# A change to a kernel

A Trainium2 kernel in Tile. Each change is traced through the code before it is run; then its result is given, and at the end why.

## The inputs

From the reference program:

~~~python
D_MODEL = 2048
BATCH = 1
SEQ = 256
DEPTH = 1
SB_HEADS = 8
SB_HEAD_DIM = 128
SB_WIDTH = SB_HEADS * SB_HEAD_DIM
Q_BLOCK = 128
S5_WIDTH = 1024
S5_GROUP = 16
S5_GROUPS = S5_WIDTH // S5_GROUP
S5_STATE = 64
ML_HEADS = 4
ML_HEAD_DIM = 256
ML_WIDTH = ML_HEADS * ML_HEAD_DIM
ML_CHUNK = 64
ML_CONV = 4
N_GROUPS = 4
EXPERTS_PER_GROUP = 8
N_EXPERTS = N_GROUPS * EXPERTS_PER_GROUP
TOP_K = 2
EXPERT_FF = 256
EPS = 1e-6
IN_SIZES = (SB_WIDTH, SB_WIDTH, SB_WIDTH,
            S5_WIDTH,
            ML_WIDTH, ML_WIDTH, ML_WIDTH, ML_WIDTH,
            ML_HEADS, ML_HEADS,
            D_MODEL, D_MODEL, D_MODEL)
IN_COLS = sum(IN_SIZES)
kernel_name = "hybrid_sb_s5_mlstm_hmoe_adaln"
~~~

The reference program's inputs, by name, type and shape:

~~~text
x: float32 [1, 256, 2048]
c: float32 [1, 2048]
norm_mix_g: float32 [1, 2048]
norm_moe_g: float32 [1, 2048]
final_g: float32 [2048]
w_ada: float32 [1, 2048, 12288]
b_ada: float32 [1, 12288]
w_in: float32 [1, 2048, 14344]
ml_conv: float32 [1, 4, 2048]
ml_i_bias: float32 [1, 4]
ml_f_bias: float32 [1, 4]
s5_lam_re: float32 [1, 64, 64]
s5_lam_im: float32 [1, 64, 64]
s5_log_dt: float32 [1, 64]
s5_b_re: float32 [1, 64, 64, 16]
s5_b_im: float32 [1, 64, 64, 16]
s5_c_re: float32 [1, 64, 16, 64]
s5_c_im: float32 [1, 64, 16, 64]
s5_d: float32 [1, 1024]
s5_w_glu: float32 [1, 1024, 1024]
p_sb: float32 [1, 1024, 2048]
p_s5: float32 [1, 1024, 2048]
p_ml: float32 [1, 1024, 2048]
w_out: float32 [1, 2048, 2048]
moe_w_group: float32 [1, 2048, 4]
moe_b_group: float32 [1, 4]
moe_w_router: float32 [1, 2048, 32]
moe_b_router: float32 [1, 32]
moe_w1: float32 [1, 32, 2048, 256]
moe_w3: float32 [1, 32, 2048, 256]
moe_w2: float32 [1, 32, 256, 2048]
~~~

## The kernel

This version passes the check below. Parts that the changes do not touch are left out, as marked.

~~~python
import math
from contextlib import ExitStack
import numpy as np
import concourse.bass as bass
import concourse.tile as tile
from concourse import mybir
from concourse._compat import with_exitstack
F32 = mybir.dt.float32
F32R = mybir.dt.float32r
I32 = mybir.dt.int32
AF = mybir.ActivationFunctionType
ALU = mybir.AluOpType
AX = mybir.AxisListType
PSUM = bass.MemoryType.PSUM
P = 128
D = 2048
T = 256
W = 1024
NE = 32
FF = 256
# ... lines 21 to 36 left out
def kernel_body(ctx: ExitStack, tc: tile.TileContext, A, out, dbg=None):
# ... lines 38 to 41 left out
    cp = pool("cp", bufs=1)
    st = pool("st", bufs=3)
    ps = pool("ps", bufs=4, space=PSUM)
    def psum(tag, name):
        return ps.tile([P, 512], F32, tag=tag, name=name)
    cst = cp.tile([P, CONST_COLS], F32, name="cst")
    nc.gpsimd.dma_start(out=cst, in_=A["consts"])
    ident = cst[:, 0:128]
# ... lines 50 to 52 left out
    ones = cst[:, 512:640]
    iota = cst[:, 640:768]
# ... lines 55 to 57 left out
    iota4 = cst[:, 1298:1302]
# ... lines 59 to 69 left out
    gmoe = cp.tile([P, 4, 4], F32, name="gmoe")
# ... lines 71 to 74 left out
    def load_raw(src_ap, shape, name, rp=None, bufs=None):
        raw = (rp or st).tile([P, 2048], F32, tag="raw", bufs=bufs, name=name)
        n = 1
        for s in shape:
            n *= s
        names = "abc"[:len(shape)]
        v = raw[:, :n]
        if len(shape) > 1:
            kw = {names[i]: shape[i] for i in range(len(shape))}
            v = v.rearrange(f"p ({' '.join(names)}) -> p {' '.join(names)}", **kw)
        nc.sync.dma_start(out=v, in_=src_ap)
        return v
    def split(src, shape, name):
        hi = st.tile([P, 1024], F32R, tag="hi", name=name + "h")
        lo = st.tile([P, 1024], F32R, tag="lo", name=name + "l")
        names = "abc"[:len(shape)]
        kw = {names[i]: shape[i] for i in range(len(shape))}
        hv, lv = hi, lo
        if len(shape) > 1:
            pat = f"p ({' '.join(names)}) -> p {' '.join(names)}"
            hv, lv = hi.rearrange(pat, **kw), lo.rearrange(pat, **kw)
        nc.scalar.copy(out=hv, in_=src)
        nc.vector.tensor_tensor(out=lv, in0=src, in1=hv.bitcast(F32), op=ALU.subtract)
        return hv, lv
    def wsplit(src_ap, name):
        raw = load_raw(src_ap, (4, 512), name)
        parts = [split(raw[:, 2 * h:2 * h + 2, :], (2, 512), f"{name}_{h}") for h in range(2)]
        return lambda kk: (parts[kk // 2][0][:, kk % 2], parts[kk // 2][1][:, kk % 2])
    def mm3(o, lhs, rhs, start, stop, **kw):
        nc.tensor.matmul(o, lhsT=lhs[0], rhs=rhs[0], start=start, stop=False, **kw)
        nc.tensor.matmul(o, lhsT=lhs[0], rhs=rhs[1], start=False, stop=False, **kw)
        nc.tensor.matmul(o, lhsT=lhs[1], rhs=rhs[0], start=False, stop=stop, **kw)
# ... lines 107 to 154 left out
    def transpose(o, i, n):
        nc.tensor.transpose(o, i, ident[:n, :n])
    def scoped(name, **kw):
        es = ExitStack()
        return es, es.enter_context(tc.tile_pool(name=name, bufs=1, reuse_waits="tile", **kw))
    dr = pool("dr", bufs=1, space=bass.MemoryType.DRAM)
# ... lines 161 to 163 left out
    modc = cp.tile([P, 6, 16], F32, name="modc")
    G1 = cp.tile([P, 16], F32, name="G1")
    def ada_cols(v, acc, ncols, kcols):
        pt = psum("ms", f"adac{v}_{kcols}")
# ... lines 168 to 187 left out
    def ada_rest():
        for v in (2, 3, 4, 5):
            for half in range(2):
                acc = pbp.tile([P, 1024], F32, tag="acc", bufs=1, name=f"accr{v}_{half}")
                for jr in range(4):
                    for kp in range(2):
                        c0 = v * D + 1024 * half
                        raw = load_raw(A["w_ada"][512 * jr:512 * jr + 512, c0:c0 + 1024]
# ... lines 196 to 211 left out
        for tt in range(2):
            junk = st.tile([P, D], F32, tag="raw", name=f"junk{tt}")
            nc.scalar.activation(junk, x_sb[:, tt, :], AF.Square, accum_out=ss[:, tt:tt + 1])
        nc.scalar.activation(rstd, ss, AF.Sqrt, bias=eps_t, scale=1.0 / D)
        nc.vector.reciprocal(rstd, rstd)
        for tt in range(2):
            nc.vector.tensor_scalar(x_sb[:, tt, :], x_sb[:, tt, :], rstd[:, tt:tt + 1], None, op0=ALU.mult)
    def hT_block(j):
        sl = slice(4 * j, 4 * j + 4)
# ... lines 221 to 223 left out
        for kp in range(2):
            pt = psum("ms", f"xT{j}_{kp}").rearrange("p (k t) -> p k t", k=2)
            for q in range(2):
                kk = 2 * kp + q
# ... lines 228 to 230 left out
            for q in range(2):
                kk = 2 * kp + q
                k = 4 * j + kk
                nc.scalar.activation(h[:, kk, :], pt[:, q, :], AF.Identity, bias=modc[:, 0, k:k + 1],
                                     scale=G1[:, k:k + 1])
        nc.scalar.copy(out=hT[0][:, sl, :], in_=h)
# ... lines 237 to 239 left out
    def s5_params():
# ... lines 241 to 254 left out
        V = nc.vector
        xr, xi = t32(), t32()
        V.tensor_tensor(out=v2(xr), in0=v2(lre), in1=dtb, op=ALU.mult)
        V.tensor_tensor(out=v2(xi), in0=v2(lim), in1=dtb, op=ALU.mult)
# ... lines 259 to 276 left out
        V.tensor_tensor(out=cm1, in0=sh, in1=sh, op=ALU.mult)
# ... lines 278 to 284 left out
        V.tensor_tensor(out=em, in0=em, in1=xc, op=ALU.mult)
        V.tensor_tensor(out=mk, in0=xc, in1=xr, op=ALU.is_equal)
        V.tensor_scalar(em2, er, 1.0, None, op0=ALU.subtract)
        V.tensor_tensor(out=em, in0=em, in1=em2, op=ALU.subtract)
        V.tensor_tensor(out=em, in0=em, in1=mk, op=ALU.mult)
        V.tensor_tensor(out=em, in0=em, in1=em2, op=ALU.add)
        nr, ni, lr = t32(), t32(), t32()
        V.tensor_tensor(out=nr, in0=em, in1=cm1, op=ALU.mult)
        V.tensor_tensor(out=nr, in0=nr, in1=em, op=ALU.add)
        V.tensor_tensor(out=nr, in0=nr, in1=cm1, op=ALU.add)
        V.tensor_tensor(out=ni, in0=er, in1=sn, op=ALU.mult)
        V.tensor_scalar(lr, cm1, 1.0, None, op0=ALU.add)
        V.tensor_tensor(out=lr, in0=lr, in1=er, op=ALU.mult)
        dn, t1, cr, ci = t32(), t32(), t32(), t32()
        V.tensor_tensor(out=dn, in0=lre, in1=lre, op=ALU.mult)
        V.tensor_tensor(out=t1, in0=lim, in1=lim, op=ALU.mult)
        V.tensor_tensor(out=dn, in0=dn, in1=t1, op=ALU.add)
        V.reciprocal(dn, dn)
        V.tensor_tensor(out=cr, in0=nr, in1=lre, op=ALU.mult)
        V.tensor_tensor(out=t1, in0=ni, in1=lim, op=ALU.mult)
        V.tensor_tensor(out=cr, in0=cr, in1=t1, op=ALU.add)
        V.tensor_tensor(out=cr, in0=cr, in1=dn, op=ALU.mult)
        V.tensor_tensor(out=ci, in0=ni, in1=lre, op=ALU.mult)
        V.tensor_tensor(out=t1, in0=nr, in1=lim, op=ALU.mult)
        V.tensor_tensor(out=ci, in0=ci, in1=t1, op=ALU.subtract)
        V.tensor_tensor(out=ci, in0=ci, in1=dn, op=ALU.mult)
        pt = psum("ms", "s5c")
# ... lines 312 to 319 left out
        V.tensor_copy(out=LI, in_=pt[:, 32:64])
        V.tensor_scalar(LIn, pt[:, 32:64], -1.0, None, op0=ALU.mult)
        V.tensor_copy(out=cf, in_=pt[:, 64:128].rearrange("p (r j) -> p r j", r=2))
# ... lines 323 to 334 left out
        for r, (a0, a1, op) in enumerate(((0, 1, ALU.subtract), (1, 0, ALU.add))):
            V.tensor_tensor(out=ta, in0=br, in1=cb(a0), op=ALU.mult)
            V.tensor_tensor(out=tb, in0=bi, in1=cb(a1), op=ALU.mult)
            for g in range(2):
                sl = slice(64 * g, 64 * g + 64)
# ... lines 340 to 352 left out
        for r, nm in enumerate(("s5_c_re", "s5_c_im")):
# ... lines 354 to 367 left out
        pt = psum("ms", "stgT")
        transpose(pt[:, :72], stg, 72)
        tapd = cp.tile([P, 72], F32, name="tapd")
        V.tensor_copy(out=tapd, in_=pt[:, :72])
        s5["tap"] = tapd[:, :64].rearrange("p (w c) -> p w c", w=4)
        s5["d"] = tapd[:, 64:72]
    def ev_copy(dst, c0, scale=None):
# ... lines 375 to 400 left out
    def s5_run():
# ... lines 402 to 405 left out
        V = nc.vector
        for tb in range(T // TB):
# ... lines 408 to 410 left out
            for r in range(2):
                for u4 in range(2):
                    bank = [psum("ms", f"bub{tb}_{r}_{u4}_{q}").rearrange("p (u t) -> p u t", u=4)
                            for q in range(4)]
                    for uu in range(4):
                        ut = 4 * u4 + uu
                        for q in range(4):
                            sl = slice(32 * q, 32 * q + 32)
# ... lines 419 to 423 left out
            for t in range(TB):
                cur = bu[:, :, :, t]
# ... lines 426 to 440 left out
            for u4 in range(2):
                pt = psum("ms", f"yc{tb}_{u4}").rearrange("p (u t) -> p u t", u=4)
                for uu in range(4):
                    ut = 4 * u4 + uu
                    for q in range(4):
                        sl = slice(32 * q, 32 * q + 32)
# ... lines 447 to 457 left out
        nc.scalar.copy(out=ygs[0], in_=yg)
        V.tensor_tensor(out=ygs[1], in0=yg, in1=ygs[0].bitcast(F32), op=ALU.subtract)
# ... lines 460 to 473 left out
    def gates_chunk():
# ... lines 475 to 479 left out
        wh = p1.tile([P, 16, 8], F32R, name="wifh")
        wl = p1.tile([P, 16, 8], F32R, name="wifl")
        nc.scalar.copy(out=wh, in_=wif)
        nc.vector.tensor_tensor(out=wl, in0=wif, in1=wh.bitcast(F32), op=ALU.subtract)
        bias8 = cp.tile([8, 1], F32, name="bias8")
        nc.gpsimd.dma_start(out=bias8[0:4], in_=A["ml_i_bias"].rearrange("(p o) -> p o", o=1))
        nc.gpsimd.dma_start(out=bias8[4:8], in_=A["ml_f_bias"].rearrange("(p o) -> p o", o=1))
        pt = psum("ms", "gif")
        for k in range(16):
            mm3(pt[:8, :T], (wh[:, k, :], wl[:, k, :]), (hT[0][:, k, :], hT[1][:, k, :]), k == 0, k == 15)
# ... lines 490 to 496 stand in the diff
        nc.scalar.activation(e4, f4, AF.Abs)
        nc.scalar.activation(e4, e4, AF.Exp, scale=-1.0)
        nc.scalar.activation(e4, e4, AF.Ln, bias=ones[:4, 0:1])
        V.scalar_tensor_tensor(f4, f4, 0.0, e4, op0=ALU.min, op1=ALU.subtract)
        on4 = cp.tile([4, T], F32, name="on4")
        nc.gpsimd.memset(on4, 1.0)
        V.tensor_tensor_scan(e4, on4, f4, 0.0, op0=ALU.mult, op1=ALU.add)
        F4 = e4
        a4 = i4
        V.tensor_tensor(out=a4, in0=i4, in1=F4, op=ALU.subtract)
        M4 = p1.tile([4, T], F32, name="M4")
        V.tensor_tensor_scan(M4, on4, a4, 0.0, op0=ALU.mult, op1=ALU.max)
        em4 = F4
        V.tensor_tensor(out=em4, in0=F4, in1=M4, op=ALU.add)
        nc.scalar.activation(em4, em4, AF.Exp, scale=-1.0)
# ... lines 512 to 515 left out
        V.tensor_copy(out=acol, in_=pa[:, :8].rearrange("p (s h) -> p s h", s=2))
# ... lines 517 to 524 left out
        V = nc.vector
# ... lines 526 to 532 left out
        nc.scalar.activation(E, E, AF.Exp, scale=-1.0)
# ... lines 534 to 544 left out
    def mlstm_out(h, hh, S, v_sb, o_sb, rec4, yd):
        V = nc.vector
        pn = psum("ms", f"num{h}").rearrange("p (v t) -> p v t", v=2)
        for vt in range(2):
            c0 = 256 * hh + 128 * vt
            for s in range(2):
                o, t0, t1 = SEG[s]
                nc.tensor.matmul(pn[:, vt, t0:t1], lhsT=v_sb[:, s, c0:c0 + 128], rhs=S[:, o:o + t1 - t0],
                                 start=(s == 0), stop=(s == 1))
        pr = psum("ms", f"rb{h}")
        nc.tensor.matmul(pr[:, :T], lhsT=sel4[:, h, :], rhs=rec4, start=True, stop=True)
        y = p1.tile([P, 2, T], F32, tag="mly", name=f"mly{h}")
# ... lines 557 to 563 stand in the diff
        nc.scalar.activation(r4, den_ps[:4, :T], AF.Abs)
        V.tensor_tensor(out=r4, in0=r4, in1=ml["em4"], op=ALU.max)
        V.reciprocal(r4, r4)
        return r4
    def sb_head(h, hh, qt, kt, v_sb, yd):
        V = nc.vector
        pz = psum("ms", f"z{h}")
        for s in range(2):
            o, t0, t1 = SEG[s]
            nc.tensor.matmul(pz[:, o:o + t1 - t0], lhsT=kt[:, hh, 128 * s:128 * s + 128], rhs=qt[:, hh, t0:t1],
# ... lines 574 to 577 left out
        nc.scalar.activation(l, l, AF.Exp, scale=-1.0)
        nc.scalar.activation(l, l, AF.Ln, bias=ones[:, 0:1])
        sp = p1.tile([P, 384], F32, tag="sbs", bufs=2, name=f"sbs{h}")
        V.scalar_tensor_tensor(sp, z, 0.0, l, op0=ALU.max, op1=ALU.add)
        V.scalar_tensor_tensor(l, z, 0.0, l, op0=ALU.min, op1=ALU.subtract)
        for o in (0, 256):
            V.tensor_tensor(out=sp[:, o:o + 128], in0=sp[:, o:o + 128], in1=lt, op=ALU.mult)
        pr = psum("ms", f"rest{h}")
        nc.tensor.matmul(pr[:, 0:256], lhsT=gt, rhs=sp[:, 0:256], start=True, stop=False)
        nc.tensor.matmul(pr[:, 128:256], lhsT=ones, rhs=sp[:, 256:384], start=False, stop=True)
        nc.tensor.matmul(pr[:, 256:384], lhsT=gt, rhs=sp[:, 256:384], start=True, stop=True)
        V.tensor_tensor(out=l, in0=l, in1=pr[:, :384], op=ALU.subtract)
        nc.scalar.activation(l, l, AF.Exp)
        for o in (0, 256):
            V.tensor_tensor(out=l[:, o:o + 128], in0=l[:, o:o + 128], in1=lt, op=ALU.mult)
        py = psum("ms", f"sy{h}")
        for s in range(2):
            o, t0, t1 = SEG[s]
            nc.tensor.matmul(py[:, t0:t1], lhsT=v_sb[:, s, 128 * hh:128 * hh + 128], rhs=l[:, o:o + t1 - t0],
# ... lines 597 to 603 stand in the diff
    mlq0 = {}
    def qk_tile(nm, i):
        mlq0[nm, i] = p1.tile([P, 4, T], F32, tag=f"{nm[-1]}{i}", name=f"{nm}{i}")
        return mlq0[nm, i]
    early = [ChanChunk(f"u{i}", rows4(w_in, COL["u"] + 512 * i), 16, hT, "mm", ev_copy(u_sb, 4 * i))
# ... lines 609 to 618 left out
    for _ in s5g:
# ... lines 620 to 648 left out
        for nm, t in (("mlq", mq), ("mlk", mk)):
# ... lines 650 to 655 left out
        for hh in range(2):
# ... lines 657 to 660 left out
        for hh in range(2):
            mlstm_out(2 * i + hh, hh, SS[hh], mv, mo, rec4, ymld)
    for i in range(2):
        sq, sk = qk_tile("sbq", i), qk_tile("sbk", i)
        for nm, t, sc in (("sbq", sq, 128.0 ** -0.5), ("sbk", sk, None)):
# ... lines 666 to 668 left out
        for hh in range(4):
# ... lines 670 to 679 left out
    def yload(nm, yd):
        y = ytiles(nm)
        raw = load_raw(yd, (8, T), nm + "r")
        nc.scalar.copy(out=y[0], in_=raw)
# ... lines 684 to 687 left out
        for c4 in range(4):
# ... lines 689 to 711 left out
    for _ in s5r:
# ... lines 713 to 716 left out
        for c4 in range(2):
# ... lines 718 to 720 left out
    for _ in adag:
# ... lines 722 to 724 left out
    mh = [cp.tile([P, 16, T], F32R, tag=f"H{i}", name=f"mh{i}") for i in range(2)]
    for c4 in range(4):
        sl = slice(4 * c4, 4 * c4 + 4)
        nc.scalar.copy(out=mh[0][:, sl, :], in_=mT[:, sl, :])
        nc.vector.tensor_tensor(out=mh[1][:, sl, :], in0=mT[:, sl, :], in1=mh[0][:, sl, :].bitcast(F32),
                                op=ALU.subtract)
# ... lines 731 to 762 stand in the diff
        nc.scalar.activation(r, r, AF.Sqrt, bias=eps_t, scale=1.0 / D)
# ... lines 764 to 812 stand in the diff
        mx = sm([P, 2], nm + "mx")
        V.tensor_reduce(out=mx, in_=src, axis=AX.X, op=ALU.max)
        oh = sm([P, 2, n], nm + "oh")
        mn = sm([P, 2], nm + "mn")
        V.tensor_tensor(out=oh, in0=src, in1=mx[:, :, None].to_broadcast([P, 2, n]), op=ALU.is_equal)
        V.scalar_tensor_tensor(oh, oh, -100.0, iot[:, None, :].to_broadcast([P, 2, n]), op0=ALU.mult, op1=ALU.add)
        V.tensor_reduce(out=mn, in_=oh, axis=AX.X, op=ALU.min)
        V.tensor_tensor(out=oh, in0=oh, in1=mn[:, :, None].to_broadcast([P, 2, n]), op=ALU.is_equal)
        return mx, oh
    gm, oh = first_max(G, 4, iota4, "g")
    prk = psum("ms", "rank")
# ... lines 824 to 849 stand in the diff
    gw = sm([P, 2], "gw")
    V.tensor_reduce(out=gw, in_=ex, axis=AX.X, op=ALU.add)
    V.reciprocal(gw, gw)
    eg4 = sm([P, 2, 8, 4], "eg4")
    V.tensor_tensor(out=eg4, in0=E.rearrange("p t g e -> p t e g"),
                    in1=oh[:, :, None, :].to_broadcast([P, 2, 8, 4]), op=ALU.mult)
    eg = sm([P, 2, 8], "eg")
    V.tensor_reduce(out=eg, in_=eg4, axis=AX.X, op=ALU.add)
# ... lines 858 to 862 left out
    V.tensor_tensor(out=dd, in0=v2, in1=v1, op=ALU.subtract)
    nc.scalar.activation(dd, dd, AF.Exp)
    w1t = sm([P, 2], "w1t")
    V.tensor_scalar(w1t, dd, 1.0, None, op0=ALU.add)
    V.reciprocal(w1t, w1t)
    V.tensor_tensor(out=w1t, in0=w1t, in1=gw, op=ALU.mult)
    V.tensor_tensor(out=dd, in0=dd, in1=w1t, op=ALU.mult)
    V.tensor_tensor(out=oh1, in0=oh1, in1=w1t[:, :, None].to_broadcast([P, 2, 8]), op=ALU.mult)
# ... lines 871 to 917 stand in the diff
        parts = [split(raw[:, :, 2 * h:2 * h + 2, :].rearrange("p w k f -> p k w f"), (2, 2, 256),
                       f"w13_{e}_{j}_{h}") for h in range(2)]
# ... lines 920 to 934 stand in the diff
        pt = psum("ms", f"hT{e}")
        for f in range(2):
            transpose(pt[:, 128 * f:128 * f + 128], s1[:, 128 * f:128 * f + 128], P)
        hh = [pd.tile([P, 2, 128], F32R, tag=f"hh{i}", bufs=2, name=f"hh{i}_{e}") for i in range(2)]
# ... lines 939 to 1053 stand in the diff
    s5_log_dt=(64,), s5_b_re=(64, 64, 16), s5_b_im=(64, 64, 16), s5_c_re=(64, 16, 64), s5_c_im=(64, 16, 64),
    s5_d=(W,), s5_w_glu=(W, W), p_sb=(W, D), p_s5=(W, D), p_ml=(W, D), w_out=(D, D), moe_w_group=(D, 4),
    moe_b_group=(4,), moe_w_router=(D, 32), moe_b_router=(32,), moe_w1=(NE, D, FF), moe_w3=(NE, D, FF),
    moe_w2=(NE, FF, D))
def kernel(**inputs):
    import concourse.bacc as bacc
# ... lines 1060 to 1072 left out
~~~

## The check

Each version is built for the chip and then run in the instruction-level simulator with its race detector on. The run must end, and the outputs must be finite and agree with the reference within bounds. A version can fail by a data race, a semaphore race, a deadlock, NaN or inf, wrong values, a read of memory that it has not written, or a refusal by the build. The simulator fills memory that was never written with NaN and refuses most reads of bytes that still belong to an earlier tile. Tile gives a tile its slot at its first write; tiles of one tag take their slots in the order in which the code first writes them, while other ready work may be reordered; a deadlock over slots is found when the kernel is built.

## Change 1, to the kernel above

~~~diff
--- before.py
+++ after.py
@@ -490,7 +490,7 @@
         g8 = p1.tile([8, T], F32, name="g8")
         nc.scalar.activation(g8, pt[:8, :T], AF.Identity, bias=bias8)
         f4 = p1.tile([4, T], F32, tag="f4", name="f4")
-        nc.sync.dma_start(out=f4, in_=g8[4:8, :])
+        nc.gpsimd.dma_start(out=f4, in_=g8[4:8, :])
         i4 = g8[0:4, :]
         V = nc.vector
         e4 = p1.tile([4, T], F32, name="e4")
@@ -557,7 +557,7 @@
         for vt in range(2):
             V.tensor_tensor(out=y[:, vt, :], in0=o_sb[:, 2 * hh + vt, :], in1=pr[:, :T], op=ALU.mult)
         V.tensor_tensor(out=y, in0=y, in1=pn, op=ALU.mult)
-        nc.sync.dma_start(out=yd[:, 2 * h:2 * h + 2, :], in_=y)
+        nc.gpsimd.dma_start(out=yd[:, 2 * h:2 * h + 2, :], in_=y)
     def mlstm_rec(den_ps):
         V = nc.vector
         r4 = p1.tile([4, T], F32, tag="f4", name="r4")
@@ -597,7 +597,7 @@
                              start=(s == 0), stop=(s == 1))
         y = p1.tile([P, T], F32, tag="sby", bufs=2, name=f"sby{h}")
         nc.scalar.copy(out=y, in_=py[:, :T])
-        nc.sync.dma_start(out=yd[:, h, :], in_=y)
+        nc.gpsimd.dma_start(out=yd[:, h, :], in_=y)
     w_in = A["w_in"]
     u_sb = pbp.tile([P, 8, T], F32, tag="u", name="u_sb")
     s5g = s5_params()
@@ -731,32 +731,68 @@
     p2s.close()
     pu.close()
     pb.close()
+    V = nc.vector
     pd = pool("pd", bufs=1, reuse_waits="tile")
     x1 = pd.tile([P, 2, D], F32, name="x1")
     nc.sync.dma_start(out=x1, in_=A["x"].rearrange("(t p) d -> p t d", p=P))
-    def bcast_rows(v, dst):
-        for j in range(4):
-            dg = pd.tile([P, 128, 4], F32, tag="dg", name=f"dg{v}{j}")
-            nc.vector.tensor_tensor(out=dg, in0=ident[:, :, None].to_broadcast([P, 128, 4]),
-                                    in1=modc[:, v, None, 4 * j:4 * j + 4].to_broadcast([P, 128, 4]), op=ALU.mult)
-            pt = psum("ms", f"bc{v}{j}")
-            nc.tensor.matmul(pt, lhsT=ones, rhs=dg.rearrange("p q k -> p (q k)"), start=True, stop=True)
-            nc.scalar.copy(out=dst[:, 512 * j:512 * j + 512], in_=pt)
-    gb = pd.tile([P, D], F32, tag="gb", name="g1b")
-    bcast_rows(2, gb)
+    grow = dr.tile([2, D], F32, name="grow")
+    def gate_row(i, v):
+        nc.gpsimd.dma_start(out=grow[i].rearrange("(j q k) -> q j k", q=P, k=4),
+                            in_=modc[:, v, :].rearrange("p (j k) -> p j k", k=4))
+        dst = pd.tile([P, D], F32, tag="gb", name=f"gb{v}")
+        nc.gpsimd.dma_start(out=dst, in_=grow[i].rearrange("(o c) -> o c", o=1).to_broadcast([P, D]))
+        return dst
+    gb1 = gate_row(0, 2)
+    wr = pd.tile([P, 16, 36], F32, name="wr")
+    for nm, n, o in (("moe_w_group", 4, 0), ("moe_w_router", 32, 4)):
+        wt = pd.tile([P, 4, 4 * n], F32, tag="jk", bufs=2, name=f"{nm}_t")
+        nc.gpsimd.dma_start(out=wt, in_=A[nm].rearrange("(j p k) c -> p j (k c)", p=P, k=4))
+        nc.gpsimd.tensor_copy(out=wr[:, :, o:o + n], in_=wt.rearrange("p j (k c) -> p (j k) c", k=4))
+    rb = pd.tile([1, 36], F32, name="rb")
+    nc.gpsimd.dma_start(out=rb[:, 0:4], in_=A["moe_b_group"].rearrange("(o c) -> o c", o=1))
+    nc.gpsimd.dma_start(out=rb[:, 4:36], in_=A["moe_b_router"].rearrange("(o c) -> o c", o=1))
+    G2 = cp.tile([P, 16], F32, name="G2")
+    V.scalar_tensor_tensor(G2, modc[:, 4, :], 1.0, gmoe.rearrange("p j k -> p (j k)"), op0=ALU.add, op1=ALU.mult)
+    wg = pd.tile([P, 16, 36], F32, name="wg")
+    V.tensor_tensor(out=wg, in0=wr, in1=G2[:, :, None].to_broadcast([P, 16, 36]), op=ALU.mult)
     ssp = cp.tile([P, 2, 4], F32, name="ssp")
-    jk = pd.tile([P, 512], F32, tag="jk", bufs=2, name="jk0")
+    L2 = pd.tile([P, 36], F32, name="L2")
+    def shift_logits():
+        pt = psum("ms", "l2r")
+        for k in range(16):
+            nc.tensor.matmul(pt[:1, :36], lhsT=modc[:, 3, k:k + 1], rhs=wr[:, k, :], start=(k == 0), stop=(k == 15))
+        row = pd.tile([1, 36], F32, name="l2row")
+        V.tensor_tensor(out=row, in0=pt[:1, :36], in1=rb, op=ALU.add)
+        pt = psum("ms", "l2b")
+        nc.tensor.matmul(pt[:, :36], lhsT=ones[0:1, :], rhs=row, start=True, stop=True)
+        V.tensor_copy(out=L2, in_=pt[:, :36])
+    L1 = pd.tile([P, 2, 36], F32, name="L1")
     def ev_out(c4):
         def f(tt, b):
             sl = slice(512 * c4, 512 * c4 + 512)
             tmp = pd.tile([P, 512], F32, tag="jk", bufs=2, name=f"ot{c4}{tt}")
-            nc.vector.tensor_tensor(out=tmp, in0=b, in1=gb[:, sl], op=ALU.mult)
-            nc.vector.tensor_tensor(out=x1[:, tt, sl], in0=x1[:, tt, sl], in1=tmp, op=ALU.add)
-            nc.scalar.activation(tmp, x1[:, tt, sl], AF.Square, accum_out=ssp[:, tt, c4:c4 + 1])
+            V.tensor_tensor(out=tmp, in0=b, in1=gb1[:, sl], op=ALU.mult)
+            V.tensor_tensor(out=x1[:, tt, sl], in0=x1[:, tt, sl], in1=tmp, op=ALU.add)
+            sq = pd.tile([P, 512], F32, tag="sq", name=f"sq1_{c4}{tt}")
+            nc.scalar.activation(sq, x1[:, tt, sl], AF.Square, accum_out=ssp[:, tt, c4:c4 + 1])
+            pt = psum("ms", f"x1T{c4}{tt}").rearrange("p (k t) -> p k t", k=4)
+            for kk in range(4):
+                transpose(pt[:, kk, :], x1[:, tt, 512 * c4 + kk:512 * c4 + 512:4], P)
+            xt = pd.tile([P, 4, 128], F32, tag="x1T", bufs=2, name=f"x1Ts{c4}{tt}")
+            V.tensor_copy(out=xt, in_=pt)
+            pt = psum("ms", f"logits{c4}{tt}")
+            for kk in range(4):
+                nc.tensor.matmul(pt[:, :36], lhsT=xt[:, kk, :], rhs=wg[:, 4 * c4 + kk, :], start=(kk == 0),
+                                 stop=(kk == 3))
+            if c4 == 0:
+                V.tensor_copy(out=L1[:, tt, :], in_=pt[:, :36])
+            else:
+                V.tensor_tensor(out=L1[:, tt, :], in0=L1[:, tt, :], in1=pt[:, :36], op=ALU.add)
+            if c4 == 0 and tt == 1:
+                shift_logits()
         return f
     for c4 in range(4):
         TokChunk(f"wo{c4}", rows_kp(A["w_out"], 512 * c4), 16, mh, "mm", ev_out(c4)).run()
-    V = nc.vector
     def rstd_of(ssparts, nm):
         r = cp.tile([P, 2], F32, name=nm)
         V.tensor_reduce(out=r, in_=ssparts, axis=AX.X, op=ALU.add)
@@ -764,49 +800,13 @@
         V.reciprocal(r, r)
         return r
     r2 = rstd_of(ssp, "r2")
-    G2 = cp.tile([P, 16], F32, name="G2")
-    V.scalar_tensor_tensor(G2, modc[:, 4, :], 1.0, gmoe.rearrange("p j k -> p (j k)"), op0=ALU.add, op1=ALU.mult)
-    xnt = [pd.tile([P, D], F32, tag="XG1", bufs=3, name=f"xn2_{i}") for i in range(2)]
-    xs = [cp.tile([P, 2, D], F32R, tag=f"H{i}", name=f"xs{i}") for i in range(2)]
-    for tt in range(2):
-        V.tensor_scalar(xnt[tt], x1[:, tt, :], r2[:, tt:tt + 1], None, op0=ALU.mult)
-    h2t = [pd.tile([P, 8, T], F32, tag="XG0", bufs=3, name=f"h2T{i}") for i in range(2)]
-    for j in range(4):
-        for kp in range(2):
-            pt = psum("ms", f"h2p{j}{kp}").rearrange("p (k t) -> p k t", k=2)
-            for q in range(2):
-                kk = 2 * kp + q
-                for tt in range(2):
-                    transpose(pt[:, q, tt * 128:tt * 128 + 128], xnt[tt][:, 512 * j + kk:512 * j + 512:4], P)
-            for q in range(2):
-                k = 4 * j + 2 * kp + q
-                if q == 0:
-                    nc.scalar.activation(h2t[k // 8][:, k % 8, :], pt[:, q, :], AF.Identity, bias=modc[:, 3, k:k + 1],
-                                         scale=G2[:, k:k + 1])
-                else:
-                    V.tensor_scalar(h2t[k // 8][:, k % 8, :], pt[:, q, :], G2[:, k:k + 1], modc[:, 3, k:k + 1], op0=ALU.mult,
-                                    op1=ALU.add)
-    wr = pd.tile([P, 16, 36], F32, name="wr")
-    for nm, n, o in (("moe_w_group", 4, 0), ("moe_w_router", 32, 4)):
-        wt = pd.tile([P, 4, 4 * n], F32, tag="jk", bufs=2, name=f"{nm}_t")
-        nc.gpsimd.dma_start(out=wt, in_=A[nm].rearrange("(j p k) c -> p j (k c)", p=P, k=4))
-        nc.gpsimd.tensor_copy(out=wr[:, :, o:o + n], in_=wt.rearrange("p j (k c) -> p (j k) c", k=4))
-    rb = pd.tile([P, 36], F32, name="rb")
-    nc.gpsimd.dma_start(out=rb[:, 0:4], in_=A["moe_b_group"].rearrange("(o c) -> o c", o=1).to_broadcast([P, 4]))
-    nc.gpsimd.dma_start(out=rb[:, 4:36], in_=A["moe_b_router"].rearrange("(o c) -> o c", o=1).to_broadcast([P, 32]))
-    pl = psum("ms", "logits")
-    for tt in range(2):
-        for k in range(16):
-            nc.tensor.matmul(pl[:, 36 * tt:36 * tt + 36], lhsT=h2t[k // 8][:, k % 8, 128 * tt:128 * tt + 128], rhs=wr[:, k, :],
-                             start=(k == 0), stop=(k == 15))
-    for tt in range(2):
-        nc.scalar.copy(out=xs[0][:, tt, :], in_=xnt[tt])
-        V.tensor_tensor(out=xs[1][:, tt, :], in0=xnt[tt], in1=xs[0][:, tt, :].bitcast(F32), op=ALU.subtract)
+    gb2 = gate_row(1, 5)
     def sm(shape, nm):
         return pd.tile(shape, F32, name=nm)
     lg = sm([P, 2, 36], "lg")
-    V.tensor_tensor(out=lg, in0=pl[:, :72].rearrange("p (t c) -> p t c", t=2),
-                    in1=rb[:, None, :].to_broadcast([P, 2, 36]), op=ALU.add)
+    for tt in range(2):
+        V.scalar_tensor_tensor(lg[:, tt, :], L1[:, tt, :], r2[:, tt:tt + 1], L2, op0=ALU.mult,
+                               op1=ALU.add)
     G = lg[:, :, 0:4]
     E = lg[:, :, 4:36].rearrange("p t (g e) -> p t g e", g=4)
     def first_max(src, n, iot, nm):
@@ -824,26 +824,50 @@
     nc.tensor.matmul(prk[:, 0:4], lhsT=lt, rhs=oh[:, 0, :], start=True, stop=True)
     nc.tensor.matmul(prk[:, 4:8], lhsT=ones, rhs=oh[:, 0, :], start=True, stop=False)
     nc.tensor.matmul(prk[:, 4:8], lhsT=lt, rhs=oh[:, 1, :], start=False, stop=True)
+    xs = [cp.tile([P, 2, D], F32R, tag=f"H{i}", name=f"xs{i}") for i in range(2)]
+    def xs_piece(tt, c):
+        sl = slice(1024 * c, 1024 * c + 1024)
+        nc.scalar.activation(xs[0][:, tt, sl], x1[:, tt, sl], AF.Copy, scale=r2[:, tt:tt + 1])
+        V.scalar_tensor_tensor(xs[1][:, tt, sl], x1[:, tt, sl], r2[:, tt:tt + 1], xs[0][:, tt, sl].bitcast(F32),
+                               op0=ALU.mult, op1=ALU.subtract)
+    xs_piece(0, 0)
     rk4 = sm([P, 2, 4], "rk4")
     V.tensor_tensor(out=rk4, in0=prk[:, :8].rearrange("p (t g) -> p t g", t=2), in1=oh, op=ALU.mult)
     rank = sm([P, 2], "rank_t")
     V.tensor_reduce(out=rank, in_=rk4, axis=AX.X, op=ALU.add)
     sel = pd.tile([P, 2, 4, 128], F32R, name="sel")
-    for tt in range(2):
-        for g in range(4):
+    def sel_group(g):
+        for tt in range(2):
             V.tensor_scalar(sel[:, tt, g, :], iota, rank[:, tt:tt + 1], oh[:, tt, g:g + 1], op0=ALU.is_equal,
                             op1=ALU.mult)
-    cnt_ps = psum("ms", "cnt")
-    for tt in range(2):
-        nc.tensor.matmul(cnt_ps[:1, 0:4], lhsT=ones[:, 0:1], rhs=oh[:, tt, :], start=(tt == 0), stop=(tt == 1))
-    big = pd.tile([1, 4], F32, name="big")
-    cnt2 = pd.tile([1, 2], F32, name="cnt2")
-    V.tensor_reduce(out=cnt2[:, 0:1], in_=cnt_ps[:1, 0:4], axis=AX.X, op=ALU.max)
-    V.tensor_scalar(big, cnt_ps[:1, 0:4], 128.5, 8.0, op0=ALU.is_ge, op1=ALU.mult)
-    V.tensor_tensor(out=big, in0=big, in1=iota4[:1], op=ALU.mult)
-    V.tensor_reduce(out=cnt2[:, 1:2], in_=big, axis=AX.X, op=ALU.max)
-    cnti = pd.tile([1, 2], I32, name="cnti")
-    V.tensor_copy(out=cnti, in_=cnt2)
+    sel_group(0)
+    xs_piece(1, 0)
+    xs_piece(0, 1)
+    xs_piece(1, 1)
+    def gather(g):
+        XG = [pd.tile([P, 16, P], F32R, tag=f"XG{i}", bufs=2, name=f"XG{i}_{g}") for i in range(2)]
+        for j in range(4):
+            pt = psum("ms", f"xg{g}{j}").rearrange("p (k s) -> p k s", k=4)
+            for kk in range(4):
+                for i in range(2):
+                    for tt in range(2):
+                        nc.tensor.matmul(pt[:, kk, :], lhsT=xs[i][:, tt, 512 * j + kk:512 * j + 512:4],
+                                         rhs=sel[:, tt, g, :], start=(i == 0 and tt == 0),
+                                         stop=(i == 1 and tt == 1))
+            h = pd.tile([P, 4, P], F32, tag="x1T", bufs=2, name=f"hg{g}{j}")
+            for kk in range(4):
+                k = 4 * j + kk
+                if kk % 2 == 0:
+                    nc.scalar.activation(h[:, kk, :], pt[:, kk, :], AF.Identity, bias=modc[:, 3, k:k + 1],
+                                         scale=G2[:, k:k + 1])
+                else:
+                    V.tensor_scalar(h[:, kk, :], pt[:, kk, :], G2[:, k:k + 1], modc[:, 3, k:k + 1], op0=ALU.mult,
+                                    op1=ALU.add)
+            xh, xl = (XG[i][:, 4 * j:4 * j + 4, :] for i in range(2))
+            nc.scalar.copy(out=xh, in_=h)
+            V.tensor_tensor(out=xl, in0=h, in1=xh.bitcast(F32), op=ALU.subtract)
+        return XG
+    XG = gather(0)
     ex = sm([P, 2, 4], "ex")
     V.tensor_tensor(out=ex, in0=G, in1=gm[:, :, None].to_broadcast([P, 2, 4]), op=ALU.subtract)
     nc.scalar.activation(ex, ex, AF.Exp)
@@ -871,47 +895,41 @@
     V.tensor_tensor(out=oh2, in0=oh2, in1=dd[:, :, None].to_broadcast([P, 2, 8]), op=ALU.mult)
     within = sm([P, 2, 8], "within")
     V.tensor_tensor(out=within, in0=oh1, in1=oh2, op=ALU.add)
-    selT = pd.tile([P, 4, T], F32R, name="selT")
     gg = pd.tile([P, 4, 8], F32, name="gg")
-    pg = psum("ms", "gg")
-    for g in range(4):
+    def slot_gates(g):
+        pg = psum("ms", f"gg{g}")
         for tt in range(2):
-            nc.tensor.matmul(pg[:, 8 * g:8 * g + 8], lhsT=sel[:, tt, g, :].bitcast(F32), rhs=within[:, tt, :],
+            nc.tensor.matmul(pg[:, :8], lhsT=sel[:, tt, g, :].bitcast(F32), rhs=within[:, tt, :],
                              start=(tt == 0), stop=(tt == 1))
-    V.tensor_copy(out=gg, in_=pg[:, :32].rearrange("p (g e) -> p g e", g=4))
-    for g2 in range(2):
-        pt = psum("ms", f"selT{g2}").rearrange("p (g t) -> p g t", g=2)
-        for gi in range(2):
-            for tt in range(2):
-                transpose(pt[:, gi, 128 * tt:128 * tt + 128], sel[:, tt, 2 * g2 + gi, :].bitcast(F32), P)
-        nc.scalar.copy(out=selT[:, 2 * g2:2 * g2 + 2, :], in_=pt)
-    def gather(pr):
-        XG = [[None, None], [None, None]]
-        for j in range(4):
-            if j % 2 == 0:
-                for i in range(2):
-                    XG[i][j // 2] = pd.tile([P, 8, T], F32R, tag=f"XG{i}", bufs=3, name=f"XG{i}_{pr}_{j}")
-            for kp in range(2):
-                pt = psum("ms", f"xg{pr}{j}{kp}").rearrange("p (k s) -> p k s", k=2)
-                for q in range(2):
-                    kk = 2 * kp + q
-                    for i in range(2):
-                        for tt in range(2):
-                            nc.tensor.matmul(pt[:, q, :], lhsT=xs[i][:, tt, 512 * j + kk:512 * j + 512:4],
-                                             rhs=sel[:, tt, 2 * pr:2 * pr + 2, :].rearrange("p g s -> p (g s)"),
-                                             start=(i == 0 and tt == 0), stop=(i == 1 and tt == 1))
-                h = pd.tile([P, 2, T], F32, tag="hg", bufs=2, name=f"hg{pr}{j}{kp}")
-                k0 = 4 * j + 2 * kp
-                for q in range(2):
-                    k = k0 + q
-                    nc.scalar.activation(h[:, q, :], pt[:, q, :], AF.Identity, bias=modc[:, 3, k:k + 1],
-                                         scale=G2[:, k:k + 1])
-                xh, xl = (XG[i][k0 // 8][:, k0 % 8:k0 % 8 + 2, :] for i in range(2))
-                nc.scalar.copy(out=xh, in_=h)
-                V.tensor_tensor(out=xl, in0=h, in1=xh.bitcast(F32), op=ALU.subtract)
-        return XG
+        V.tensor_copy(out=gg[:, g, :], in_=pg[:, :8])
+    def sel_T(g):
+        pt = psum("ms", f"selT{g}")
+        for tt in range(2):
+            transpose(pt[:, 128 * tt:128 * tt + 128], sel[:, tt, g, :].bitcast(F32), P)
+        o = pd.tile([P, T], F32R, tag="selT", bufs=2, name=f"selTs{g}")
+        nc.scalar.copy(out=o, in_=pt[:, :T])
+        return o
+    slot_gates(0)
+    for g in range(1, 4):
+        sel_group(g)
+    cnt_ps = psum("ms", "cnt")
+    for tt in range(2):
+        nc.tensor.matmul(cnt_ps[:1, 0:4], lhsT=ones[:, 0:1], rhs=oh[:, tt, :], start=(tt == 0), stop=(tt == 1))
+    big = pd.tile([1, 4], F32, name="big")
+    cnt2 = pd.tile([1, 2], F32, name="cnt2")
+    V.tensor_reduce(out=cnt2[:, 0:1], in_=cnt_ps[:1, 0:4], axis=AX.X, op=ALU.max)
+    V.tensor_scalar(big, cnt_ps[:1, 0:4], 128.5, 8.0, op0=ALU.is_ge, op1=ALU.mult)
+    V.tensor_tensor(out=big, in0=big, in1=iota4[:1], op=ALU.mult)
+    V.tensor_reduce(out=cnt2[:, 1:2], in_=big, axis=AX.X, op=ALU.max)
+    cnti = pd.tile([1, 2], I32, name="cnti")
+    V.tensor_copy(out=cnti, in_=cnt2)
+    nraw = [0]
+    def moe_raw(name):
+        nraw[0] += 1
+        rp = st if nraw[0] % 5 in (0, 2, 4) else pd
+        return rp.tile([P, 2048], F32, tag="raw", bufs=3 if rp is st else 2, name=name)
     def moe_w13(e, j):
-        raw = st.tile([P, 2048], F32, tag="raw", name=f"w13_{e}_{j}").rearrange("p (w k f) -> p w k f", w=2, k=4)
+        raw = moe_raw(f"w13_{e}_{j}").rearrange("p (w k f) -> p w k f", w=2, k=4)
         for wi, nm in enumerate(("moe_w1", "moe_w3")):
             nc.sync.dma_start(out=raw[:, wi], in_=A[nm][e, 512 * j:512 * j + 512, :]
                               .rearrange("(p k) f -> p k f", k=4))
@@ -920,15 +938,14 @@
         def get(kk):
             return tuple(parts[kk // 2][i][:, kk % 2].rearrange("p w f -> p (w f)") for i in range(2))
         return get
-    def expert(e, XG, gi, py):
+    def expert_in(e, XG):
         g, el = divmod(e, 8)
         ph = psum("ms", f"h{e}")
         for j in range(4):
             w = moe_w13(e, j)
             for kk in range(4):
                 k = 4 * j + kk
-                sl = slice(128 * gi, 128 * gi + 128)
-                mm3(ph, (XG[0][k // 8][:, k % 8, sl], XG[1][k // 8][:, k % 8, sl]), w(kk), k == 0, k == 15)
+                mm3(ph, (XG[0][:, k, :], XG[1][:, k, :]), w(kk), k == 0, k == 15)
         s1 = pd.tile([P, FF], F32, tag="s1", bufs=2, name=f"s1_{e}")
         nc.scalar.activation(s1, ph[:, :FF], AF.Silu)
         V.scalar_tensor_tensor(s1, ph[:, FF:], gg[:, g, el:el + 1], s1, op0=ALU.mult, op1=ALU.mult)
@@ -939,115 +956,153 @@
         pv = pt[:, :256].rearrange("p (f s) -> p f s", f=2)
         nc.scalar.copy(out=hh[0], in_=pv)
         V.tensor_tensor(out=hh[1], in0=pv, in1=hh[0].bitcast(F32), op=ALU.subtract)
+        return hh
+    def expert_out(e, hh, py):
+        el = e % 8
+        w = []
         for f in range(2):
-            raw = load_raw(A["moe_w2"][e, 128 * f:128 * f + 128, :], (2048,), f"w2_{e}_{f}")
+            raw = moe_raw(f"w2_{e}_{f}")
+            nc.sync.dma_start(out=raw, in_=A["moe_w2"][e, 128 * f:128 * f + 128, :])
+            w.append(raw)
+        for f in range(2):
             for half in range(2):
-                wh, wl = split(raw[:, 1024 * half:1024 * half + 1024], (1024,), f"w2s_{e}_{f}_{half}")
+                wh, wl = split(w[f][:, 1024 * half:1024 * half + 1024], (1024,), f"w2s_{e}_{f}_{half}")
                 for c in range(2):
                     sl = slice(512 * c, 512 * c + 512)
                     mm3(py[2 * half + c], (hh[0][:, f], hh[1][:, f]), (wh[:, sl], wl[:, sl]),
                         el == 0 and f == 0, el == 7 and f == 1)
-    gb2 = pd.tile([P, D], F32, tag="gb", name="g2b")
-    bcast_rows(5, gb2)
-    ss2 = cp.tile([P, 2, 4], F32, name="ss2")
-    def combine(lhs, rhs, nm):
+    def last_out(e, hh, py):
+        w = []
+        for half in range(2):
+            raw = moe_raw(f"w2_{e}_{half}").rearrange("p (f c) -> p f c", f=2)
+            nc.sync.dma_start(out=raw, in_=A["moe_w2"][e, :, 1024 * half:1024 * half + 1024]
+                              .rearrange("(f p) c -> p f c", p=P))
+            w.append(raw)
+        for c in range(4):
+            sl = slice(512 * (c % 2), 512 * (c % 2) + 512)
+            wh, wl = split(w[c // 2][:, :, sl], (2, 512), f"w2s_{e}_{c}")
+            for f in range(2):
+                mm3(py[c], (hh[0][:, f], hh[1][:, f]), (wh[:, f], wl[:, f]), False, f == 1)
+    def evac(yh, g, py, c):
+        sl = slice(512 * c, 512 * c + 512)
+        t = pd.tile([P, 512], F32, tag="jk", bufs=2, name=f"yt{g}_{c}")
+        V.tensor_tensor(out=t, in0=py[c], in1=gb2[:, sl], op=ALU.mult)
+        nc.scalar.copy(out=yh[0][:, sl], in_=t)
+        V.tensor_tensor(out=yh[1][:, sl], in0=t, in1=yh[0][:, sl].bitcast(F32), op=ALU.subtract)
+    def combine(lhs, rhs, nm, c, after=None):
+        sl = slice(512 * c, 512 * c + 512)
         for tt in range(2):
+            pt = psum("ms", f"sc{nm}{tt}{c}")
+            for i, r in enumerate(rhs):
+                nc.tensor.matmul(pt, lhsT=lhs[:, 128 * tt:128 * tt + 128], rhs=r[:, sl],
+                                 start=(i == 0), stop=(i == len(rhs) - 1))
+            V.tensor_tensor(out=x1[:, tt, sl], in0=x1[:, tt, sl], in1=pt, op=ALU.add)
+            if after is not None:
+                after(c, tt, sl)
+    def overflow():
+        load = dict(min_val=0, skip_runtime_bounds_check_because="counted in the kernel")
+        _, (nmax,) = nc.values_load_multi_w_load_instructions(cnti[0:1, 0:1], max_val=T, **load)
+        with tc.If(nmax > 128):
+            _, (e0,) = nc.values_load_multi_w_load_instructions(cnti[0:1, 1:2], engines=[mybir.EngineType.SP],
+                                                                max_val=24, **load)
+            rk2 = pd.tile([P, 2], F32, name="rk2")
+            V.tensor_scalar(rk2, rank, 128.0, None, op0=ALU.subtract)
+            so = pd.tile([P, 2, 128], F32R, tag="x1T", bufs=2, name="so")
+            for tt in range(2):
+                V.tensor_scalar(so[:, tt, :], iota, rk2[:, tt:tt + 1], None, op0=ALU.is_equal)
+            soT = pd.tile([P, T], F32, tag="x1T", bufs=2, name="soT")
+            pt = psum("ms", "soTp")
+            for tt in range(2):
+                transpose(pt[:, 128 * tt:128 * tt + 128], so[:, tt, :].bitcast(F32), P)
+            nc.scalar.copy(out=soT, in_=pt[:, :T])
+            go = pd.tile([P, 8], F32, name="go")
+            pt = psum("ms", "gop")
+            for tt in range(2):
+                nc.tensor.matmul(pt[:, :8], lhsT=so[:, tt, :].bitcast(F32), rhs=within[:, tt, :], start=(tt == 0),
+                                 stop=(tt == 1))
+            V.tensor_copy(out=go, in_=pt[:, :8])
+            xo = pd.tile([P, 16, P], F32, tag="XG0", bufs=2, name="xo")
+            for k in range(16):
+                c0 = 512 * (k // 4) + k % 4
+                pt = psum("ms", f"xo{k}")
+                for i in range(2):
+                    for tt in range(2):
+                        nc.tensor.matmul(pt[:, :128], lhsT=xs[i][:, tt, c0:c0 + 509:4], rhs=so[:, tt, :],
+                                         start=(i == 0 and tt == 0), stop=(i == 1 and tt == 1))
+                nc.scalar.activation(xo[:, k, :], pt[:, :128], AF.Identity, bias=modc[:, 3, k:k + 1],
+                                     scale=G2[:, k:k + 1])
+            py2 = [psum("mm", f"yo{c}") for c in range(4)]
+            for el in range(8):
+                ph = psum("ms", f"ho{el}")
+                for j in range(4):
+                    raw = st.tile([P, 2048], F32, tag="raw", name=f"o13_{el}_{j}")
+                    rv = raw.rearrange("p (w k f) -> p w k f", w=2, k=4)
+                    for wi, nm in enumerate(("moe_w1", "moe_w3")):
+                        nc.sync.dma_start(out=rv[:, wi], in_=A[nm][bass.ds(e0 + el, 1), 512 * j:512 * j + 512, :]
+                                          .rearrange("o (p k) f -> p (o k) f", k=4))
+                    for kk in range(4):
+                        k = 4 * j + kk
+                        nc.tensor.matmul(ph, lhsT=xo[:, k, :], rhs=rv[:, :, kk, :], start=(k == 0), stop=(k == 15))
+                s1 = pd.tile([P, FF], F32, tag="s1", bufs=2, name=f"so1_{el}")
+                nc.scalar.activation(s1, ph[:, :FF], AF.Silu)
+                V.scalar_tensor_tensor(s1, ph[:, FF:], go[:, el:el + 1], s1, op0=ALU.mult, op1=ALU.mult)
+                pt = psum("ms", f"hoT{el}")
+                for f in range(2):
+                    transpose(pt[:, 128 * f:128 * f + 128], s1[:, 128 * f:128 * f + 128], P)
+                ho = pd.tile([P, 2, P], F32, tag="hh0", bufs=2, name=f"ho_{el}")
+                nc.scalar.copy(out=ho, in_=pt[:, :T].rearrange("p (f s) -> p f s", f=2))
+                for f in range(2):
+                    raw = st.tile([P, 2048], F32, tag="raw", name=f"o2_{el}_{f}")
+                    nc.sync.dma_start(out=raw, in_=A["moe_w2"][bass.ds(e0 + el, 1), 128 * f:128 * f + 128, :]
+                                      .rearrange("o p n -> p (o n)"))
+                    for c in range(4):
+                        nc.tensor.matmul(py2[c], lhsT=ho[:, f, :], rhs=raw[:, 512 * c:512 * c + 512],
+                                         start=(el == 0 and f == 0), stop=(el == 7 and f == 1))
+            yo = pd.tile([P, D], F32, tag="XG1", bufs=2, name="yo")
             for c in range(4):
-                sl = slice(512 * c, 512 * c + 512)
-                pt = psum("ms", f"sc{nm}{tt}{c}")
-                for i, r in enumerate(rhs):
-                    nc.tensor.matmul(pt, lhsT=lhs[:, 128 * tt:128 * tt + 128], rhs=r[:, sl],
-                                     start=(i == 0), stop=(i == len(rhs) - 1))
-                tmp = pd.tile([P, 512], F32, tag="jk", bufs=2, name=f"sct{nm}{tt}{c}")
-                V.tensor_tensor(out=tmp, in0=pt, in1=gb2[:, sl], op=ALU.mult)
-                V.tensor_tensor(out=x1[:, tt, sl], in0=x1[:, tt, sl], in1=tmp, op=ALU.add)
-    XG = None
+                V.tensor_tensor(out=yo[:, 512 * c:512 * c + 512], in0=py2[c], in1=gb2[:, 512 * c:512 * c + 512],
+                                op=ALU.mult)
+            for c in range(4):
+                combine(soT, [yo], "o", c)
+    pend = None
     for g in range(4):
-        if g % 2 == 0:
-            XG = gather(g // 2)
         py = [psum("mm", f"y{g}_{c}") for c in range(4)]
+        cur, XGn = XG, None
         for el in range(8):
-            expert(8 * g + el, XG, g % 2, py)
-        yh = [pd.tile([P, D], F32R, tag=f"Y{i}", name=f"yh{i}_{g}") for i in range(2)]
-        for c in range(4):
-            sl = slice(512 * c, 512 * c + 512)
-            nc.scalar.copy(out=yh[0][:, sl], in_=py[c])
-            V.tensor_tensor(out=yh[1][:, sl], in0=py[c], in1=yh[0][:, sl].bitcast(F32), op=ALU.subtract)
+            e = 8 * g + el
+            hh = expert_in(e, cur)
+            (last_out if e == NE - 1 else expert_out)(e, hh, py)
+            if el == 0 and pend is not None:
+                sT = sel_T(g - 1)
+                for c in range(4):
+                    combine(sT, pend, str(g - 1), c)
+            if el == 4 and g < 3:
+                slot_gates(g + 1)
+                XG = gather(g + 1)
         if g < 3:
-            combine(selT[:, g, :], yh, str(g))
-    load = dict(min_val=0, skip_runtime_bounds_check_because="counted in the kernel")
-    _, (nmax,) = nc.values_load_multi_w_load_instructions(cnti[0:1, 0:1], max_val=T, **load)
-    with tc.If(nmax > 128):
-        _, (e0,) = nc.values_load_multi_w_load_instructions(cnti[0:1, 1:2], engines=[mybir.EngineType.SP],
-                                                            max_val=24, **load)
-        rk2 = pd.tile([P, 2], F32, name="rk2")
-        V.tensor_scalar(rk2, rank, 128.0, None, op0=ALU.subtract)
-        so = pd.tile([P, 2, 128], F32R, tag="hg", bufs=2, name="so")
-        for tt in range(2):
-            V.tensor_scalar(so[:, tt, :], iota, rk2[:, tt:tt + 1], None, op0=ALU.is_equal)
-        soT = pd.tile([P, T], F32, tag="hg", bufs=2, name="soT")
-        pt = psum("ms", "soTp")
-        for tt in range(2):
-            transpose(pt[:, 128 * tt:128 * tt + 128], so[:, tt, :].bitcast(F32), P)
-        nc.scalar.copy(out=soT, in_=pt[:, :T])
-        go = pd.tile([P, 8], F32, name="go")
-        pt = psum("ms", "gop")
-        for tt in range(2):
-            nc.tensor.matmul(pt[:, :8], lhsT=so[:, tt, :].bitcast(F32), rhs=within[:, tt, :], start=(tt == 0),
-                             stop=(tt == 1))
-        V.tensor_copy(out=go, in_=pt[:, :8])
-        xo = pd.tile([P, 16, P], F32, tag="XG0", bufs=3, name="xo")
-        for k in range(16):
-            c0 = 512 * (k // 4) + k % 4
-            pt = psum("ms", f"xo{k}")
-            for i in range(2):
-                for tt in range(2):
-                    nc.tensor.matmul(pt[:, :128], lhsT=xs[i][:, tt, c0:c0 + 509:4], rhs=so[:, tt, :],
-                                     start=(i == 0 and tt == 0), stop=(i == 1 and tt == 1))
-            nc.scalar.activation(xo[:, k, :], pt[:, :128], AF.Identity, bias=modc[:, 3, k:k + 1],
-                                 scale=G2[:, k:k + 1])
-        py2 = [psum("mm", f"yo{c}") for c in range(4)]
-        for el in range(8):
-            ph = psum("ms", f"ho{el}")
-            for j in range(4):
-                raw = st.tile([P, 2048], F32, tag="raw", name=f"o13_{el}_{j}")
-                rv = raw.rearrange("p (w k f) -> p w k f", w=2, k=4)
-                for wi, nm in enumerate(("moe_w1", "moe_w3")):
-                    nc.sync.dma_start(out=rv[:, wi], in_=A[nm][bass.ds(e0 + el, 1), 512 * j:512 * j + 512, :]
-                                      .rearrange("o (p k) f -> p (o k) f", k=4))
-                for kk in range(4):
-                    k = 4 * j + kk
-                    nc.tensor.matmul(ph, lhsT=xo[:, k, :], rhs=rv[:, :, kk, :], start=(k == 0), stop=(k == 15))
-            s1 = pd.tile([P, FF], F32, tag="s1", bufs=2, name=f"so1_{el}")
-            nc.scalar.activation(s1, ph[:, :FF], AF.Silu)
-            V.scalar_tensor_tensor(s1, ph[:, FF:], go[:, el:el + 1], s1, op0=ALU.mult, op1=ALU.mult)
-            pt = psum("ms", f"hoT{el}")
-            for f in range(2):
-                transpose(pt[:, 128 * f:128 * f + 128], s1[:, 128 * f:128 * f + 128], P)
-            ho = pd.tile([P, 2, P], F32, tag="ho", name=f"ho_{el}")
-            nc.scalar.copy(out=ho, in_=pt[:, :T].rearrange("p (f s) -> p f s", f=2))
-            for f in range(2):
-                raw = st.tile([P, 2048], F32, tag="raw", name=f"o2_{el}_{f}")
-                nc.sync.dma_start(out=raw, in_=A["moe_w2"][bass.ds(e0 + el, 1), 128 * f:128 * f + 128, :]
-                                  .rearrange("o p n -> p (o n)"))
-                for c in range(4):
-                    nc.tensor.matmul(py2[c], lhsT=ho[:, f, :], rhs=raw[:, 512 * c:512 * c + 512],
-                                     start=(el == 0 and f == 0), stop=(el == 7 and f == 1))
-        yo = pd.tile([P, D], F32, tag="XG0", bufs=3, name="yo")
-        for c in range(4):
-            nc.scalar.copy(out=yo[:, 512 * c:512 * c + 512], in_=py2[c])
-        combine(soT, [yo], "o")
-    combine(selT[:, 3, :], yh, "3")
+            pend = [pd.tile([P, D], F32R, tag=f"Y{i}", name=f"yh{i}_{g}") for i in range(2)]
+            for c in range(4):
+                evac(pend, g, py, c)
+        if g == 2:
+            overflow()
+    sT = sel_T(3)
+    fg = pd.tile([P, D], F32, tag="XG0", bufs=2, name="fg")
+    nc.gpsimd.dma_start(out=fg, in_=A["final_g"].rearrange("(o c) -> o c", o=1).to_broadcast([P, D]))
+    ss3 = cp.tile([P, 2, 4], F32, name="ss3")
+    def square(c, tt, sl):
+        sq = pd.tile([P, 512], F32, tag="sq", name=f"sq{tt}{c}")
+        nc.scalar.activation(sq, x1[:, tt, sl], AF.Square, accum_out=ss3[:, tt, c:c + 1])
+    pend = [pd.tile([P, D], F32R, tag=f"Y{i}", name=f"yh{i}_3") for i in range(2)]
+    for c in range(4):
+        evac(pend, 3, py, c)
+        combine(sT, pend, "3", c, square)
+    r3 = rstd_of(ss3, "r3")
     for tt in range(2):
-        for c in range(4):
-            sl = slice(512 * c, 512 * c + 512)
-            tmp = pd.tile([P, 512], F32, tag="jk", bufs=2, name=f"sq{tt}{c}")
-            nc.scalar.activation(tmp, x1[:, tt, sl], AF.Square, accum_out=ss2[:, tt, c:c + 1])
-    fg = load_raw(A["final_g"].rearrange("(o c) -> o c", o=1).to_broadcast([P, D]), (D,), "fg")
-    r3 = rstd_of(ss2, "r3")
-    for tt in range(2):
-        V.scalar_tensor_tensor(x1[:, tt, :], x1[:, tt, :], r3[:, tt:tt + 1], fg, op0=ALU.mult, op1=ALU.mult)
-        nc.sync.dma_start(out=out[128 * tt:128 * tt + 128, :], in_=x1[:, tt, :])
+        for h in range(2):
+            sl = slice(1024 * h, 1024 * h + 1024)
+            V.scalar_tensor_tensor(x1[:, tt, sl], x1[:, tt, sl], r3[:, tt:tt + 1], fg[:, sl], op0=ALU.mult,
+                                   op1=ALU.mult)
+            nc.sync.dma_start(out=out[128 * tt:128 * tt + 128, sl], in_=x1[:, tt, sl])
 _SHAPES = dict(
     x=(T, D), c=(D,), norm_mix_g=(D,), norm_moe_g=(D,), final_g=(D,), w_ada=(D, 6 * D), b_ada=(6 * D,),
     w_in=(D, 14344), ml_conv=(4, 2 * W), ml_i_bias=(4,), ml_f_bias=(4,), s5_lam_re=(64, 64), s5_lam_im=(64, 64),
~~~

### Trace

1. The diff, in order.
- `f4`, the mLSTM `y` stores and the stick-breaking `y` stores move from `nc.sync` to `nc.gpsimd`.
- `bcast_rows` becomes `gate_row`: DRAM tile `grow` [2, D], then a broadcast load into tag `gb`.
- `wr`, `rb` ([1,36] now) and `G2` move up; `wg`, `L1`, `L2`, `sq`, `x1T` are new; `ev_out` accumulates logits.
- The `xnt`/`h2t` block goes; `lg` comes from `L1`, `r2`, `L2`.
- `xs_piece`, `sel_group`, and a per-group `gather` with `XG{i}` at bufs=2 and shape [P,16,P].
- `slot_gates`, `sel_T` (tag `selT`, bufs=2), and `moe_raw` over `st` (3) and `pd` (2).
- `expert` splits into `expert_in`/`expert_out`/`last_out`; `evac` scales by `gb2`; `combine` goes per column.
- `overflow()` moves to after g=2; the tail normalises and stores in halves.

2. The moved DMAs. `in_=g8[4:8, :]` to `f4[0:4]` changes partitions, which a DMA may do. It involves no cast and no PSUM, so the gpsimd queue is legal. Could `yload`, on sync, read `yd` before the gpsimd store lands? Issuing engine gives no order, but these are DRAM tiles with tracked accesses, and the reader waits on the store's completion semaphore, which is what the Trainium skill's DMA page demands. `on4`'s memset is written behind the `f4` DMA on Pool; even in that order `f4` needs only `g8`, so no cycle forms.

3. `gate_row`. The write pattern `"(j q k) -> q j k", q=P, k=4` gives j=4, so index d = 512j+4q+k. The source `modc[:, v, :]` as `p j k` holds the same index at partition p, column 4j+k, as the `h` activations use it. Shapes are [128,4,4] on both sides. Row 0 is written whole (128·16=2048) before the broadcast read, an overlap on one tile. The old code made the same vector with `dg` and a ones matmul. All `modc` columns that `gate_row` reads exist because `for _ in adag` is exhausted earlier.

4. Tag `gb`, one slot. `gb1` is read by `ev_out(0..3)`. `gate_row(1, 5)` stands after the four `TokChunk` runs and `rstd_of`, so its load waits for the last read of `gb1`. Does any Pool work needed by `ev_out` stand behind it? The `wr` loads and copies and the `rb` loads all precede it. Closed.

5. Router weights. `wt` takes tag `jk`: 4·16 and 4·128 floats, at most 2048 bytes, equal to the [P,512] slot. `wr` column 4j+k at partition p is model row 512j+4p+k. `wg` = `wr`·`G2[:, :, None]`, with `G2` written first by `scalar_tensor_tensor`. Every byte of `wr` (0:4, 4:36) and of `rb` (0:4, 4:36) is written.

6. `ev_out`, first trip c4=0, tt=0: x1 slice 0:512 is updated, squared with `accum_out` into column 0, then transposed through `x1[:, tt, kk:512:4]`, 128 elements each, so partition q holds row 4q+kk. That matches `wg[:, kk, :]`. Last trip c4=3: the slice 1539:2048:4 has 128 elements and pairs with `wg` index 15. Four transposes fill one bank [128,512]. The logits group opens with kk=0 and closes with kk=3 in its own bank. At c4=0 `L1[:, tt]` is copied and afterwards added to, so no NaN is read.

7. `shift_logits` runs once, at c4=0, tt=1. Output [1,36] = lhsT [128,1] against [128,36] over k=0..15, all fp32. `row` = PSUM + `rb`: one PSUM input only, as the Trainium skill's PSUM page allows. The second matmul has K=1 with both operands on partition 0. `L2` is fully written. Algebra: (x1·r2·G2 + shift)·wr + b = r2·L1 + L2, which is the line writing `lg`. Agreement holds up to fp32 rounding.

8. `xs_piece`. The tag `H{i}` slot belonged to `mh`, last read by chunk `wo3`; the first write of `xs` comes later in the code. `AF.Copy` with `scale=r2[...]`: a per-partition scale pointer is a ScalarE operand, and no bias pointer is passed. Is that legal for Copy? The Trainium skill notes special operand handling for Copy without forbidding a scale pointer; some builder risk remains. `xs[1]` subtracts the rounded part from x1·r2. The pieces (0,0),(1,0),(0,1),(1,1) cover both halves before `gather(0)`.

9. `gather`. Per j one bank with four 128-column regions; each region's four matmuls (i, tt) run in sequence, with start at (0,0) and stop at (1,1). A start in region kk=1 clears bits of finished region 0, but only bits, and nothing accumulates there again. `hg` shares `x1T` [P,4,128], same size. `sel` group g: `sel_group(0)` before `gather(0)`, groups 1..3 before the expert loop. Closed.

10. XG slots. g=0: XG_0 in use, at el=4 XG_1 takes the second. g=1, el=4: XG_2 needs XG_0, whose last reader was expert 7. g=2, el=4: XG_3 takes XG_1's slot. `overflow` after g=2: `xo` and `yo` take the XG_2 slots, whose last reader is expert 23. XG_3 stays alive for g=3. `fg` then takes `xo`'s slot. All are 8192 bytes. No cycle.

11. `pend` and `py`. g=0 evacuates into Y_0; g=1, el=0 combines it; g=1's end rewrites Y. At g=2 `pend` survives `overflow`, which uses neither Y nor `selT`. `py` holds four `mm` banks; `evac` reads all four before the next group's first matmul, and before `py2`. For g=3 `evac` comes in the tail, after which nothing needs `mm`.

12. `slot_gates(g+1)` at el=4 writes `gg[:, g+1]` before expert 8(g+1) reads it; `within` precedes `slot_gates(0)`. `sel_T` slots: groups 0..3 over two, each read by its own `combine` only.

13. `moe_raw`: numbers 1,3 go to `pd`, 2,4,5 to `st`. Expert 0 takes pd, st, pd, st, then st, pd for w2. Two w2 tiles are held together at most, against slots freed by earlier splits. `last_out`: `"(f p) c -> p f c"` gives row 128f+p, matching `hh[i][:, f]`; a split of (2,512)=1024 elements fits. Start is False with el=7 behind seven opened experts, stop at f=1; columns 1024·(c//2)+512·(c%2)=512c. Correct.

14. `overflow` tags: `so`, `soT` in the two `x1T` slots after group 3's last `h`; `so` is last read by k=15, `soT` by `combine`. `ho` shares `hh0` [P,2,128]. `yo` is scaled by `gb2` before scatter, the same product as before because selection does not mix columns. `rank`, `within`, `cnti` all exist by then.

15. Space in `pd`, large tiles. Before: 16384+2048+8192+4096+49152+2304+144+4096+4096+4096+2048+4096+16384+1024 = 118160. After: 16384+8192+4096+4608+2048+4096+32768+4096+2048+2048+4096+16384+16384+720 = 117968. No growth.

16. Tail. `square` fills `ss3[:, tt, c]` for all eight entries after each final add, then `rstd_of`. The halves 0:1024 and 1024:2048 are scaled, then stored; `fg` is complete through its DMA wait.

17. Weighing: no fault was found. The riskiest new access is `xo`/`yo` taking XG slots while XG_3 is alive; `bufs=2` with XG_2's last reader at expert 23 closes it. Residual doubt lies in the Copy scale pointer and in unprinted code. The forecast is a pass.

Verdict before the run: it passes the check (chance of passing: 84 in 100).

### Result

The version passed the check.

## Why change 1 passed

A near version deadlocked:

~~~text
DeadlockException: Deadlock detected!
Tile xo_17261 (needed by I-17242, BassTileConditionalBlock from kernel.py::1005) is waiting for a slot of tag 'XG0' of pool 'pd' (bufs=2); only 1 of that tag's slots is held (by fg_17214), but this control-flow block can't start until as many are free as its body uses.
If the tiles on a line above must be live at the same time, raise bufs= for their tag or give some of them another tag.
  line 1124, in kernel: with tile.TileContext(nc) as tc:
~~~

From that version to this one:

~~~diff
--- before.py
+++ after.py
@@ -1059,5 +1059,5 @@
                         nc.tensor.matmul(py2[c], lhsT=ho[:, f, :], rhs=raw[:, 512 * c:512 * c + 512],
                                          start=(el == 0 and f == 0), stop=(el == 7 and f == 1))
-            yo = pd.tile([P, D], F32, tag="XG0", bufs=2, name="yo")
+            yo = pd.tile([P, D], F32, tag="XG1", bufs=2, name="yo")
             for c in range(4):
                 V.tensor_tensor(out=yo[:, 512 * c:512 * c + 512], in0=py2[c], in1=gb2[:, 512 * c:512 * c + 512],
@@ -1084,4 +1084,6 @@
             for c in range(4):
                 evac(pend, g, py, c)
+        if g == 2:
+            overflow()
     sT = sel_T(3)
     fg = pd.tile([P, D], F32, tag="XG0", bufs=2, name="fg")
@@ -1094,6 +1096,4 @@
     for c in range(4):
         evac(pend, 3, py, c)
-    overflow()
-    for c in range(4):
         combine(sT, pend, "3", c, square)
     r3 = rstd_of(ss3, "r3")
~~~

The easiest place to break is the slot count of tag `XG0` around `overflow()`. The rule comes from the near version's message: a control-flow block "can't start until as many are free as its body uses".

In the near version the body wrote both `xo` and `yo` under `XG0`, so it needed two of two slots. `fg`, also `XG0`, was loaded before `overflow()` and held one. Its readers are the final `V.scalar_tensor_tensor(... fg[:, sl] ...)` lines. They scale the same `x1` that the block's `combine(soT, [yo], "o", c)` updates, so `fg` could not be released first.

The passing version changes both sides. `yo` has `tag="XG1"`, so the body uses one slot of each tag. `if g == 2: overflow()` puts the block before the first write of `fg`. At that point `XG{i}_3` holds one slot per tag. The slot of `XG{i}_2` is freed by expert 23, whose work needs nothing from the block. One slot of each tag is then enough.

Moving the call alone, with `yo` still on `XG0`, would probably deadlock on `XG0_3`, which experts 24 to 31 read after the block (not run). Retagging alone would leave one free slot beside `fg` (not run).

On a chip. No chip run of this version is shown, and a pass in the simulator leaves that open.

The trace in hindsight. The forecast was right. Step 10 decided it: `xo` and `yo` take the slots of `XG{i}_2` while `XG{i}_3` stays alive. Step 14 supports it on the other shared tags. It did not state that a block reserves all its body's slots at entry, but its count of one per tag meets that rule. The two sums of step 15, 118160 and 117968, recount correctly. Step 8's doubt about `AF.Copy` with a pointer scale is settled for build and simulator only. Steps 2 and 17 leaned on unprinted code around `yload` and elsewhere.

To carry over. When a conditional block is moved or its tiles retagged, count per tag the slots taken by tiles first written in its body, and check that this many can come free without any tile whose last reader must come after the block.
